# A change to a kernel

A Trainium2 kernel in raw Bass. Each change is traced through the code before it is run; then its result is given, and at the end why.

## The inputs

From the reference program:

~~~python
D_MODEL = 1024
BATCH = 1
SEQ = 512
DEPTH = 2
CHUNK = 64
SUB = 8
EPS = 1e-6
D_FF = 4 * D_MODEL
HALF_MIX = D_MODEL // 2
HG_DK = 128
HG_HEADS = HALF_MIX // 128
HG_DV = HALF_MIX // HG_HEADS
HG_KD = HG_HEADS * HG_DK
HG_VD = HG_HEADS * HG_DV
GLA_HEADS = HALF_MIX // 128
GLA_DV = HALF_MIX // GLA_HEADS
GLA_DK = GLA_DV // 2
GLA_KD = GLA_HEADS * GLA_DK
GLA_VD = GLA_HEADS * GLA_DV
GLA_GATE_RANK = 16
GLA_GATE_TEMP = 16.0
EVEN_SPLITS = (HG_KD, HG_KD, HG_VD, HG_VD, GLA_KD, GLA_KD, GLA_VD, GLA_VD, GLA_GATE_RANK)
EVEN_IN = 2 * HG_KD + 2 * HG_VD + 2 * GLA_KD + 2 * GLA_VD + GLA_GATE_RANK
EVEN_MIX = HG_VD + GLA_VD
MLA_HEADS = D_MODEL // 128
MLA_Q_RANK = 3 * D_MODEL // 8
MLA_KV_RANK = D_MODEL // 4
MLA_NOPE = 128
MLA_ROPE = 64
MLA_V = 128
ODD_SPLITS = (MLA_Q_RANK, MLA_KV_RANK, MLA_ROPE)
ODD_IN = MLA_Q_RANK + MLA_KV_RANK + MLA_ROPE
ROPE_THETA = 10000.0
Q_BLOCK = 128
MAX_POS_OFFSET = 8192
N_EVEN = (DEPTH + 1) // 2
N_ODD = DEPTH // 2
def setup_inputs(seed: int = 0) -> dict:
    key = jax.random.key(seed)
    ks = jax.random.split(key, 18)
    f32 = jnp.float32
    def dense(k, shape):
        return jax.random.normal(k, shape, f32) * shape[-2] ** -0.5
    def gain(k, shape):
        return 1.0 + 0.02 * jax.random.normal(k, shape, f32)
    x = jax.random.normal(ks[0], (BATCH, SEQ, D_MODEL), f32)
    offset = jax.random.randint(ks[1], (BATCH, 1), 0, MAX_POS_OFFSET, dtype=jnp.int32)
    positions = offset + jnp.arange(SEQ, dtype=jnp.int32)[None, :]
    return {
        'x': x,
        'positions': positions,
        'norm_gains': gain(ks[2], (DEPTH, 4, D_MODEL)),
        'ev_w_in': dense(ks[3], (N_EVEN, D_MODEL, EVEN_IN)),
        'hg_lb_table': 0.5 * jax.random.normal(ks[4], (N_EVEN + 1, HG_KD), f32),
        'gla_w_gate': dense(ks[5], (N_EVEN, GLA_GATE_RANK, GLA_KD)),
        'gla_b_gate': 0.1 * jax.random.normal(ks[6], (N_EVEN, GLA_KD), f32),
        'hg_out_norm': gain(ks[7], (N_EVEN, HG_DV)),
        'gla_out_norm': gain(ks[8], (N_EVEN, GLA_DV)),
        'ev_w_out': dense(ks[9], (N_EVEN, EVEN_MIX, D_MODEL)),
        'od_w_in': dense(ks[10], (N_ODD, D_MODEL, ODD_IN)),
        'mla_q_norm': gain(ks[11], (N_ODD, MLA_Q_RANK)),
        'mla_w_uq': dense(ks[12], (N_ODD, MLA_Q_RANK, MLA_HEADS * (MLA_NOPE + MLA_ROPE))),
        'mla_kv_norm': gain(ks[13], (N_ODD, MLA_KV_RANK)),
        'mla_w_ukv': dense(ks[14], (N_ODD, MLA_KV_RANK, MLA_HEADS * (MLA_NOPE + MLA_V))),
        'od_w_out': dense(ks[15], (N_ODD, MLA_HEADS * MLA_V, D_MODEL)),
        'mlp_w1': dense(ks[16], (DEPTH, D_MODEL, D_FF)),
        'mlp_w2': dense(ks[17], (DEPTH, D_FF, D_MODEL)),
    }
def setup_inputs(seed=0):
    import zlib
    import numpy as np
    out = dict(_drawn_inputs(seed))
    spreads = {}
    factors = {'hg_out_norm': 5.228, 'gla_out_norm': 5.345, 'mla_q_norm': 8.0, 'mla_kv_norm': 4.675}
    for name, (base, spread) in spreads.items():
        noise = np.random.default_rng([zlib.crc32(name.encode()), seed]).standard_normal(out[name].shape)
        drawn = base * np.exp(spread * noise) if base else spread * noise
        out[name] = __import__('jax').numpy.asarray(drawn.astype(out[name].dtype))
    for name, factor in factors.items():
        out[name] = (out[name] * factor).astype(out[name].dtype)
    return out
~~~

## The kernel

This version passes the check below. Parts that the changes do not touch are left out, as marked.

~~~python
from contextlib import ExitStack
import concourse.bass as bass
from concourse import mybir
ALU = mybir.AluOpType
ACT = mybir.ActivationFunctionType
F32 = mybir.dt.float32
F32R = mybir.dt.float32r
I32 = mybir.dt.int32
AX_X = mybir.AxisListType.X
P = 128
T = 512
D = 1024
KD = D // P
NT = T // P
F = 4 * D
GROUPS = F // D
EPS = 1e-6
EXP_MAX = -87.0
HEADS = 4
GLA_DK = 64
GATE_RANK = 16
GATE_TEMP = 16.0
LEVELS = 7
PAIRS = 7
Q_RANK_T, KV_RANK_T = 3, 2
MLA_HEADS = 8
NOPE, ROPE, VDIM = 128, 64, 128
SCALE = float(NOPE + ROPE) ** -0.5
MASKED = -1e30
HQ, HF, HI, HG, GQ, GK, GV, GR, GA = 0, 512, 1024, 1536, 2048, 2304, 2560, 3072, 3584
V_LB, V_BG, V_HGN, V_GLN, V_QN, V_KVN, V_ROWS = 64, 72, 74, 75, 76, 79, 81
STAGE, SPLIT = 2, 4
UNIT = KD * P
TWO_PI_A, TWO_PI_B, TWO_PI_C = 6.28125, 0.0019350051879882812, 3.0199159819567e-07
MAGIC = 12582912.0
PI_IN = 3.1415925
def trunk(nc, x, positions, norm_gains, ev_w_in, hg_lb_table, gla_w_gate, gla_b_gate, hg_out_norm,
          gla_out_norm, ev_w_out, od_w_in, mla_q_norm, mla_w_uq, mla_kv_norm, mla_w_ukv, od_w_out,
          mlp_w1, mlp_w2, rope_const, out):
    PACKS = [("gla", 0), ("gla", 1), ("hg", 0), ("hg", 1), ("hg", 2), ("hg", 3)]
    HEAD = [4, 5, 6, 7, 0, 1, 2, 3]
    PACK_OF = [0, 0, 1, 1, 2, 3, 4, 5]
    FIRST = [0, 2, 4, 5, 6, 7]
    def gate_col(o):
        return GR + (HEAD[o] - 4) * P if HEAD[o] >= 4 else HG + HEAD[o] * P
    def key_tiles(p):
        kind, a = PACKS[p]
        if kind == "gla":
            return [(("k", p), GK + a * P), (("q", p), GQ + a * P), (("z", p), None)]
        return [(("f", p), HF + a * P), (("q", p), HQ + a * P)]
    def value_tiles(p):
        kind, a = PACKS[p]
        return [(("v", o), (GV + (HEAD[o] - 4) * P) if kind == "gla" else HI + a * P)
                for o in range(8) if PACK_OF[o] == p]
    GATES = [(), (), (0, 1), (2, 3), (4,), (5,), (6, 7), ()]
    SLOTS = []
    for st in range(8):
        values = value_tiles(st - 1) if 1 <= st < 7 else []
        turned = [(("w", o), None) for (_, o), _ in values]
        keys = key_tiles(st) if st < 6 else []
        gates = [(("g", o), gate_col(o)) for o in GATES[st]]
        todo = values + (keys or gates)[:1] + turned + (keys + gates)[1:]
        items = [(st - 1, lv) for lv in range(LEVELS + 2)] if 1 <= st < 7 else []
        groups = [(o, c) for o in range(8) if PACK_OF[o] == st - 2 for c in range(NT)] if st >= 2 else []
        todo = todo or [(None, None)] * NT
        long_ = [i for i, (tile, col) in enumerate(todo) if col is not None or tile is None]
        n = len(long_)
        for i, (tile, col) in enumerate(todo):
            a, b = (long_.index(i), long_.index(i) + 1) if i in long_ else (0, 0)
            SLOTS.append((tile, col, items[a * len(items) // n:b * len(items) // n],
                          groups[a * len(groups) // n:b * len(groups) // n],
                          st if i == len(todo) - 1 and st < 6 else None))
    SLOTS += [(None, None, [], [], None)] * 4
    OUTPUTS, SQUARES, SUMS, MIXES = [[[] for _ in SLOTS] for _ in range(4)]
    pending = []
    for i, (tile, col, _, groups, _) in enumerate(SLOTS):
        if col is not None or tile is None:
            OUTPUTS[i] = pending
            pending = groups
            for o, c in OUTPUTS[i]:
                if c == NT - 1:
                    SQUARES[i].append(o)
    square_slot = [i for i in range(len(SLOTS)) for _ in SQUARES[i]] + [len(SLOTS) - 2]
    for o in range(8):
        gap = min(square_slot[o + 1] - square_slot[o], 3)
        MIXES[square_slot[o] + gap].append(o)
        SUMS[square_slot[o] + gap - 1].append(o)
    def rows(w, c0, c1):
        return w[:, c0:c1].rearrange("(k p) c -> p k c", p=P)
    units = []
    tile_of_unit = []
    tile_no = {}
    unit_no = {}
    def add_tile(name, unit=None):
        tile_no[name] = len(tile_no)
        if unit is not None:
            tile_of_unit[unit] = tile_no[name]
    def add_unit(name, loads):
        unit_no[name] = len(units)
        units.append(loads)
        tile_of_unit.append(None)
        return unit_no[name]
# ... lines 103 to 106 left out
    for tile, col, *_ in SLOTS:
        if tile is not None:
            add_tile(tile, None if col is None else add_unit(tile, [((KD, P), 0, P, rows(w, col, col + P))]))
    for m in range(KD):
        add_tile(("eo", m), add_unit(("eo", m), [((KD, P), 0, P, rows(ev_w_out[0], m * P, (m + 1) * P))]))
        add_tile(("x2", m))
    def add_mlp(layer):
        for g in range(GROUPS):
            for m in range(2 * KD):
                add_tile(("mlp", layer, g, m), add_unit(("mlp", layer, g, m), None))
# ... lines 117 to 156 left out
    def unit_size(u):
        return UNIT if units[u] is None else units[u][0][0][0] * units[u][0][0][1]
    with ExitStack() as ctx:
        def sb(name, shape, dt=F32, scope=ctx):
            return scope.enter_context(nc.sbuf_tensor(name, shape, dt))
        def sem(name):
            return ctx.enter_context(nc.semaphore(name))
# ... lines 164 to 206 left out
        GATE_SLOTS = 6
# ... lines 208 to 221 left out
        bank = [ctx.enter_context(nc.psum_tensor(f"bank{b}", [P, T], F32)) for b in range(2)]
        pp = [ctx.enter_context(nc.psum_tensor(f"pp{b}", [P, 8, P], F32)) for b in range(2)]
        po = ctx.enter_context(nc.psum_tensor("po", [P, T], F32))
        misc = ctx.enter_context(nc.psum_tensor("misc", [P, T], F32))
# ... lines 226 to 264 left out
        def says(name, s, value):
            read[tile_no[name]] = (s, value)
# ... lines 267 to 281 left out
        says(("ga", 0), ga_ready, 1)
        for (what, i) in [t for t, *_ in SLOTS if t is not None]:
            says((what, i), *{"f": (f_clamped, i - 1), "g": (gate_ready, i + 1), "q": (q_ready, i + 1),
                              "k": (k_ready, i + 1), "z": (z_read, i + 1), "v": (v_raw, i + 1), "w": (v_ready, i + 1)}[what])
        for k in range(KD):
            says(("x2", k), x2_ready, k + 1)
        def wait_read(eng, n):
            eng.wait_ge(*read[n])
        def wait_bank(eng, n, i=None):
            if i is None:
                if n >= 2:
                    wait_read(eng, n - 2)
            else:
                s, value = read[n - 2]
                eng.wait_ge(s, value + KD * (i - 1))
        def wait_tile(eng, n, i=0):
            eng.wait_ge(tile_done, n + 1 + 16 * i)
        def split_high(act, u, i=0):
            if u >= n_units:
                return
            act.wait_ge(stage_in[u % STAGE], loaded[u] + 16 * (16 // STAGE) * i)
            if u >= SPLIT:
                act.wait_ge(tile_done, tile_of_unit[u - SPLIT] + 1 + 16 * i)
            n = unit_size(u)
            nc.scalar.copy(w_hi[:, u % SPLIT, 0:n], stage[:, u % STAGE, 0:n]).then_inc(hi_ready, 1)
        def split_low(dve, u, i=0):
            if u >= n_units:
                return
            dve.wait_ge(hi_ready, u + 1 + 16 * i)
            n = unit_size(u)
            nc.vector.tensor_tensor(w_lo[:, u % SPLIT, 0:n], stage[:, u % STAGE, 0:n],
                                    w_hi[:, u % SPLIT, 0:n].bitcast(F32), ALU.subtract).then_inc(lo_ready, 1)
        AHEAD_HI, AHEAD_LO = SPLIT, SPLIT - 1
        class Chain:
            def __init__(self, eng, s):
                self.eng, self.sem, self.n = eng, s, 0
            def link(self, ins, i=0, per=0):
                self.n += 1
                ins.then_inc(self.sem, 1)
                self.eng.wait_ge(self.sem, self.n + per * i)
        def halves(ap, L):
            return ap.rearrange("p (b h j) -> p b h j", h=2, j=L)
        def gain(layer, n, k):
            c = (layer * 4 + n) * KD + k
            return vec[:, c:c + 1]
# ... lines 327 to 332 left out
            def stage_free(u, i=0):
                if u >= STAGE:
                    sp.wait_ge(hi_ready, u - STAGE + 1 + 16 * i)
                    sp.wait_ge(lo_ready, u - STAGE + 1 + 16 * i)
            def load(u):
                stage_free(u)
                for shape, c0, c1, src in units[u]:
                    size = shape[0] * shape[1]
                    slot = stage[:, u % STAGE, 0:size].rearrange("p (k c) -> p k c", k=shape[0])
                    if c0 is None:
                        dst = slot[:, c1, :].rearrange("p (h c) -> p h c", c=P)
                    else:
                        dst = slot[:, :, c0:c1]
                    sp.dma_start(dst, src).then_inc(stage_in[u % STAGE], 16)
# ... lines 347 to 373 left out
        def _(pool):
# ... lines 375 to 382 left out
            for lv in range(2, LEVELS):
                L = 64 >> lv
# ... lines 385 to 392 left out
            for p in range(len(PACKS)):
                pool.wait_ge(b_ready, p + 1)
                for lv in range(LEVELS + 1):
# ... lines 396 to 398 left out
                    L = 64 >> lv
                    if lv < LEVELS:
                        ref = halves(b_sb[:, :], L)[:, :, 0, L - 1:L]
                    else:
                        L = P // 2
                        ref = halves(b_sb[:, :], L)[:, :, 1, L - 1:L]
                    shape = [P, T // (2 * L), 2 * L]
                    nc.gpsimd.tensor_tensor(dec[:, item % 3, :].rearrange("p (b j) -> p b j", j=2 * L),
                                            b_sb[:, :].rearrange("p (b j) -> p b j", j=2 * L),
                                            ref.to_broadcast(shape), ALU.subtract).then_inc(d_ready, 1)
            pool.wait_ge(mix_ready, 8)
            pool.dma_start(x_tok[:, :, :], x[0].rearrange("(t p) d -> p t d", p=P)).then_inc(x_again, 16)
            pool.wait_ge(y_zero[0], 1)
            ch.link(nc.gpsimd.memset(mask_q[:, :], 0.0))
            ch.link(nc.gpsimd.memset(mask_k[:, :], 0.0))
            nc.gpsimd.memset(mask_q[0:1, 0:P // 2], MASKED).then_inc(consts_ready, 1)
            nc.gpsimd.memset(mask_k[0:1, P // 2:P], 1.0).then_inc(consts_ready, 1)
        @block.scalar
        def _(act):
            ch = Chain(act, act_chain)
            small = [(0, norm_gains.rearrange("l n (k p) -> (l n k) p", p=P)),
                     (V_LB, hg_lb_table.rearrange("r (h p) -> (r h) p", p=P)),
                     (V_BG, gla_b_gate.rearrange("e (k p) -> (e k) p", p=P)),
                     (V_HGN, hg_out_norm), (V_GLN, gla_out_norm),
                     (V_QN, mla_q_norm.rearrange("e (k p) -> (e k) p", p=P)),
                     (V_KVN, mla_kv_norm.rearrange("e (k p) -> (e k) p", p=P))]
            for r, src in small:
                act.dma_start(vrows[r:r + src.shape[0], :], src).then_inc(vec_in, 16)
            act.dma_start(w_gate[:, :], gla_w_gate[0]).then_inc(vec_in, 16)
            act.dma_start(ropec[:, :], rope_const).then_inc(vec_in, 16)
            def inv_rms(src, width, slot, ready):
                ch.link(nc.scalar.activation(rinv[:, slot, :], src, ACT.Ln, bias=eps[:, 0:1], scale=1.0 / width))
                nc.scalar.activation(rinv[:, slot, :], rinv[:, slot, :], ACT.Exp, scale=-0.5).then_inc(ready, 1)
            def pre_norm(j, xs, hs):
                for k in range(KD):
                    act.wait_ge(x_ready, xs + k + 1)
                    if k >= 2:
                        act.wait_ge(sq_used[j], k - 1)
                    nc.scalar.activation(sq[:, k % 2, :], xT[:, k, :], ACT.Square).then_inc(sq_ready[j], 1)
                act.wait_ge(sq_used[j], KD)
                inv_rms(misc[:, :], D, 0, r_ready[j])
                for k in range(KD):
                    act.wait_ge(h_f32, hs + k + 1)
                    nc.scalar.copy(h_hi[:, k, :], tmp[:, k % 2, :]).then_inc(h_high, 1)
            def y_square(j, ys, m):
                act.wait_ge(y_ready[j], ys + m + 1)
                if m >= 2:
                    act.wait_ge(sq_used[j], m - 1)
                nc.scalar.activation(sq[:, m % 2, :], y[:, m, :], ACT.Square).then_inc(sq_ready[j], 1)
            def post_norm(j):
                act.wait_ge(sq_used[j], KD)
                inv_rms(misc[:, :], D, 1, r_ready[j])
            def pump(u, i=0):
                split_high(act, u + AHEAD_HI, i)
            nc.scalar.preload_act_table_set("natural_log_exp_and_others")
            act.wait_ge(consts_ready, 4)
            act.wait_ge(vec_ready, 2)
            nc.scalar.activation(lbt[:, 1:3, :], lbt[:, 1:3, :], ACT.Exp).then_inc(vec_ready, 1)
            for u in range(AHEAD_HI):
                split_high(act, u)
            pre_norm(0, 0, 0)
            n = tile_no[("ga", 0)]
            wait_tile(act, n)
            nc.scalar.copy(ga_t[:, :], bank[n % 2][0:GATE_RANK, :]).then_inc(ga_ready, 1)
            pump(unit_no[("ga", 0)])
            def decay(p, lv):
                s = 1.0 if PACKS[p][0] == "hg" else 1.0 / GATE_TEMP
                item = p * (LEVELS + 2) + lv
                d = dec[:, item % 3, :]
                if lv <= LEVELS:
                    act.wait_ge(d_ready, p * (LEVELS + 1) + lv + 1)
                if lv < LEVELS:
                    v = halves(d, 64 >> lv)
                    nc.scalar.activation(v[:, :, 0, :], v[:, :, 0, :], ACT.Exp, scale=-s).then_inc(e_ready, 1)
                    nc.scalar.activation(v[:, :, 1, :], v[:, :, 1, :], ACT.Exp, scale=s).then_inc(e_ready, 1)
                elif lv == LEVELS:
                    nc.scalar.activation(d, d, ACT.Exp, scale=-s).then_inc(e_ready, 1)
                    if p >= 2:
                        act.wait_ge(state_ready, p - 1)
                    last = b_sb[:, :].rearrange("p (c j) -> p c j", j=P)[:, :, P - 1]
                    nc.scalar.activation(e_last[:, p % 2, :], last, ACT.Exp, scale=s).then_inc(e_ready, 1)
                else:
                    act.wait_ge(xl_ready, item - 2)
                    nc.scalar.activation(d, b_sb[:, :], ACT.Exp, scale=s).then_inc(e_ready, 1)
            def sigmoid(t, clamped, ready):
                act.wait_ge(*clamped)
                ch.link(nc.scalar.activation(t, t, ACT.Exp, scale=-1.0))
                ch.link(nc.scalar.activation(t, t, ACT.Ln, bias=1.0))
                nc.scalar.activation(t, t, ACT.Exp, scale=-1.0).then_inc(ready, 1)
            def evacuate(what, i):
                n = tile_no[(what, i)]
                ps = bank[n % 2][:, :]
                wait_tile(act, n)
                if what in ("q", "k") and i >= 3:
                    act.wait_ge(p_done, NT * FIRST[i - 2])
                if what == "f":
# ... lines 495 to 520 left out
            def head_square(o):
                act.wait_ge(o_done, o + 1)
                if o >= 1:
                    act.wait_ge(o_sum, o)
                    act.wait_ge(mix_ready, o)
                nc.scalar.activation(sq[:, 0, :], po[:, :], ACT.Square).then_inc(o_sq, 1)
                nc.scalar.activation(sq[:, 1, :], po[:, :], ACT.Copy).then_inc(o_read, 1)
            def head_norm(o):
                act.wait_ge(o_sum, o + 1)
                if o >= 1:
                    act.wait_ge(mix_f32, o)
                inv_rms(misc[:, :], P, 0, o_rinv)
            def head_high(o):
                act.wait_ge(mix_f32, o + 1)
                nc.scalar.copy(a_hi[:, HEAD[o], :], sq[:, 1, :]).then_inc(mix_high, 1)
            for i, (tile, col, items, groups, end) in enumerate(SLOTS):
                if tile is not None:
                    evacuate(*tile)
                    if col is not None:
                        pump(unit_no[tile])
                for p, lv in items:
# ... lines 542 to 548 left out
                for o, c in groups:
                    p = PACK_OF[o]
                    if c == 0 and FIRST[p] == o:
                        act.wait_ge(ket_done, p + 1)
                        nc.scalar.activation(ke_t[:, :, :].rearrange("p c d -> p (c d)"), misc[:, 0:(NT - 1) * P],
                                             ACT.Copy).then_inc(ket_ready, 1)
            def linear_out(name, j):
                for m in range(KD):
                    if m >= 1:
                        y_square(j, 0, m - 1)
                    wait_tile(act, tile_no[(name, m)])
                    pump(unit_no[(name, m)])
                y_square(j, 0, KD - 1)
                post_norm(j)
            linear_out("eo", 1)
            pre_norm(2, KD, KD)
            def mlp(layer, j):
                n0, u0 = tile_no[("mlp", layer, 0, 0)], unit_no[("mlp", layer, 0, 0)]
                def group(i, last):
                    for m in range(2 * KD):
                        n = n0 + m
                        wait_tile(act, n, i)
                        if m < KD:
                            if m >= 2:
                                act.wait_ge(hid_f32[layer], m - 1 + KD * i)
                            nc.scalar.activation(sq[:, m % 2, :], bank[n % 2][:, :], ACT.Relu).then_inc(relu_ready[layer], 1)
                        if not last or m < 2 * KD - AHEAD_HI or layer == 0:
                            pump(u0 + m, i)
                        if m < KD:
                            act.wait_ge(hid_f32[layer], m + 1 + KD * i)
                            nc.scalar.copy(a_hi[:, m, :], tmp[:, m % 2, :]).then_inc(hid_high[layer], 1)
                        elif last and m > KD:
                            y_square(j, (GROUPS - 1) * KD, m - KD - 1)
                with act.Fori(0, GROUPS - 1) as i:
                    group(i, False)
                group(GROUPS - 1, True)
                y_square(j, (GROUPS - 1) * KD, KD - 1)
                post_norm(j)
            mlp(0, 3)
            pre_norm(4, 2 * KD, 2 * KD)
            for m in range(5):
                n = tile_no[("oi", m)]
# ... lines 591 to 619 left out
            def q_evacuate(a):
                if a == 1:
                    act.wait_ge(rope_ready, 1)
                for hh in range(2):
                    n = tile_no[("qn", a, hh)]
                    wait_tile(act, n)
                    nc.scalar.activation(qn[:, a % 2, hh, :], bank[n % 2][:, :], ACT.Copy,
                                         scale=SCALE).then_inc(qn_ready, 1)
                pump(unit_no[("qn", a)])
                wait_tile(act, tile_no[("qr", a, 1)])
                pump(unit_no[("qr", a)])
            def att_out(h):
                act.wait_ge(pv_done, h + 1)
                nc.scalar.copy(a_hi[:, h, :], po[:, :]).then_inc(att_high, 1)
            q_evacuate(0)
            for j in range(4 * MLA_HEADS + 2):
                if j % 8 == 0 and j // 8 + 1 < MLA_HEADS // 2:
                    q_evacuate(j // 8 + 1)
                if j < 4 * MLA_HEADS:
                    width = (j % 4 + 1) * P
                    act.wait_ge(nmax_ready, j + 1)
                    nc.scalar.activation(prob[:, j % 3, 0:width], s_bank[j % 3][:, 0:width], ACT.Exp,
                                         bias=stat[:, 0, j:j + 1], accum_out=stat[:, 1, j:j + 1]).then_inc(prob_exp, 1)
                if j >= 6 and j % 4 == 2:
                    att_out(j // 4 - 1)
            att_out(MLA_HEADS - 1)
            linear_out("oo", 5)
            pre_norm(6, 3 * KD, 3 * KD + 5)
            mlp(1, 7)
        @block.vector
        def _(dve):
            ch = Chain(dve, dve_chain)
            def pump(u, i=0):
                split_low(dve, u + AHEAD_LO, i)
            def pre_norm(j, layer, which, hs):
                dve.wait_ge(r_ready[j], 1)
                for k in range(KD + 1):
                    if 2 <= k < KD:
                        dve.wait_ge(h_ready, hs + k - 1)
                    if k < KD:
                        nc.vector.scalar_tensor_tensor(out=tmp[:, k % 2, :], in0=xT[:, k, :], scalar=gain(layer, which, k),
                                                       in1=rinv[:, 0, :], op0=ALU.mult, op1=ALU.mult).then_inc(h_f32, 1)
                    if k >= 1:
                        dve.wait_ge(h_high, hs + k)
                        nc.vector.tensor_tensor(h_lo[:, k - 1, :], tmp[:, (k - 1) % 2, :],
                                                h_hi[:, k - 1, :].bitcast(F32), ALU.subtract).then_inc(h_ready, 1)
                dve.wait_ge(h_ready, hs + KD)
            def post_norm(j, layer, which):
                dve.wait_ge(r_ready[j], 1)
                for k in range(KD):
                    ch.link(nc.vector.scalar_tensor_tensor(out=y[:, k, :], in0=y[:, k, :], scalar=gain(layer, which, k),
                                                           in1=rinv[:, 1, :], op0=ALU.mult, op1=ALU.mult))
                    nc.vector.tensor_tensor(xT[:, k, :], xT[:, k, :], y[:, k, :], ALU.add).then_inc(x_ready, 1)
            dve.wait_ge(vec_done, 1)
            nc.vector.tensor_copy(vec[:, :], misc[:, 0:V_ROWS]).then_inc(vec_ready, 1)
            dve.wait_ge(vec_ready, 1)
            t0, t1 = vec[:, V_LB:V_LB + HEADS], vec[:, V_LB + HEADS:V_LB + 2 * HEADS]
            ch.link(nc.vector.tensor_tensor(lbt[:, 0, :], t0, t1, ALU.max))
            ch.link(nc.vector.tensor_tensor(lbt[:, 1, :], t0, lbt[:, 0, :], ALU.subtract))
            nc.vector.tensor_tensor(lbt[:, 2, :], t1, lbt[:, 0, :], ALU.subtract).then_inc(vec_ready, 1)
            dve.wait_ge(vec_ready, 3)
            ch.link(nc.vector.tensor_tensor(lbt[:, 0, :], lbt[:, 1, :], lbt[:, 2, :], ALU.add))
            ch.link(nc.vector.reciprocal(lbt[:, 3, :], lbt[:, 0, :]))
            ch.link(nc.vector.tensor_tensor(lbt[:, 4, :], lbt[:, 1, :], lbt[:, 3, :], ALU.mult))
            ch.link(nc.vector.tensor_scalar(lbt[:, 5, :], lbt[:, 4, :], -1.0, 1.0, ALU.mult, ALU.add))
            for b in range(2):
                nc.vector.memset(pp[b][:, 0, :], 0.0).then_inc(p_zero, 1)
            for k in range(KD):
                n = tile_no[("x", k)]
                wait_tile(dve, n)
                nc.vector.tensor_copy(xT[:, k, :], bank[n % 2][:, :]).then_inc(x_ready, 1)
            for u in range(AHEAD_LO):
                split_low(dve, u)
            pre_norm(0, 0, 0, 0)
            wait_tile(dve, tile_no[("ga", 0)])
            pump(unit_no[("ga", 0)])
            def decayed(p, lv):
                item = p * (LEVELS + 2) + lv
                q, k, e, x_ = qs[p % 3], ks[p % 3], dec[:, item % 3, :], xls[p % 2]
                done = p * (2 * LEVELS + 3) + 2 * lv
                dve.wait_ge(e_ready, done + 2 if lv <= LEVELS else done + 1)
                if lv < LEVELS:
                    L = 64 >> lv
                    nc.vector.tensor_tensor(halves(x_[:, lv, :], L)[:, :, 0, :], halves(k, L)[:, :, 0, :],
                                            halves(e, L)[:, :, 0, :], ALU.mult)
                    nc.vector.tensor_tensor(halves(x_[:, lv, :], L)[:, :, 1, :], halves(q, L)[:, :, 1, :],
                                            halves(e, L)[:, :, 1, :], ALU.mult).then_inc(xl_ready, 1)
                elif lv == LEVELS:
                    if p >= 1:
                        dve.wait_ge(ket_done, p)
                    nc.vector.tensor_tensor(ke[:, :], k, e, ALU.mult).then_inc(xl_ready, 1)
                else:
                    if p >= 2:
                        dve.wait_ge(o_done, FIRST[p - 1])
                    nc.vector.tensor_tensor(qes[p % 2], q, e, ALU.mult).then_inc(xl_ready, 1)
            def clamp(what, i):
                n = tile_no[(what, i)]
                wait_tile(dve, n)
                if what == "f":
                    dve.wait_ge(b_ready, i)
                    nc.vector.tensor_scalar(t_f[:, :], bank[n % 2][:, :], EXP_MAX, None, ALU.max).then_inc(f_clamped, 1)
                else:
                    dve.wait_ge(f_gate, 2)
                    if i >= 1:
                        dve.wait_ge(gate_ready, i)
                    nc.vector.tensor_scalar(t_g[:, :], bank[n % 2][:, :], EXP_MAX, None, ALU.max).then_inc(g_clamped, 1)
# ... lines 726 to 745 left out
            def cumulate(p):
                dve.wait_ge(f_log, p + 1)
                dve.wait_ge(f_gate, p + 1)
                for c in range(NT):
                    s = slice(c * P, (c + 1) * P)
                    ins = nc.vector.tensor_tensor_scan(b_sb[:, s], ones[:, :], t_f[:, s], 0.0, ALU.mult, ALU.add)
                ins.then_inc(b_ready, 1)
            def head_gate(o):
                dve.wait_ge(o_rinv, o + 1)
                g = V_HGN if HEAD[o] < 4 else V_GLN
                ch.link(nc.vector.scalar_tensor_tensor(out=sq[:, 1, :], in0=sq[:, 1, :], scalar=vec[:, g:g + 1],
                                                       in1=rinv[:, 0, :], op0=ALU.mult, op1=ALU.mult))
                dve.wait_ge(gate_ready, o + 1)
                nc.vector.tensor_tensor(sq[:, 1, :], sq[:, 1, :], y[:, o % GATE_SLOTS, :], ALU.mult).then_inc(mix_f32, 1)
            def head_low(o):
                dve.wait_ge(mix_high, o + 1)
                nc.vector.tensor_tensor(a_lo[:, HEAD[o], :], sq[:, 1, :], a_hi[:, HEAD[o], :].bitcast(F32),
                                        ALU.subtract).then_inc(mix_ready, 1)
            def update_state(p):
                dve.wait_ge(kv_done, p + 1)
                kv = misc[:, 0:(NT - 1) * P].rearrange("p (c d) -> p c d", c=NT - 1)
                ch.link(nc.vector.tensor_copy(state[:, 0, :], kv[:, 0, :]))
                for cc in range(1, NT - 1):
                    ins = nc.vector.scalar_tensor_tensor(
                        out=state[:, cc, :], in0=state[:, cc - 1, :], scalar=e_last[:, p % 2, cc:cc + 1],
                        in1=kv[:, cc, :], op0=ALU.mult, op1=ALU.add)
                    if cc < NT - 2:
                        ch.link(ins)
                ins.then_inc(state_ready, 1)
            def group(o, c):
# ... lines 776 to 783 left out
                nc.vector.tensor_reduce(a_sb[:, idx % 4, :], pm.rearrange("p (l t) -> p t l", l=PAIRS),
                                        AX_X, ALU.add).then_inc(a_ready, 1)
                if c == 1 and FIRST[PACK_OF[o]] == o:
                    update_state(PACK_OF[o])
            for i, (tile, col, items, groups, end) in enumerate(SLOTS):
                if tile is not None:
                    if tile[0] in "fg":
                        clamp(*tile)
                    if col is not None:
                        wait_tile(dve, tile_no[tile])
                        pump(unit_no[tile])
# ... lines 795 to 797 left out
                for p, lv in items:
                    decayed(p, lv)
                if end is not None:
                    cumulate(end)
                for o in MIXES[i]:
# ... lines 803 to 805 left out
            def linear_out(name, j):
                for m in range(KD):
                    n = tile_no[(name, m)]
                    wait_tile(dve, n)
                    nc.vector.tensor_copy(y[:, m, :], bank[n % 2][:, :]).then_inc(y_ready[j], 1)
                    pump(unit_no[(name, m)])
                    if name == "eo":
                        n = tile_no[("x2", m)]
                        wait_tile(dve, n)
                        nc.vector.tensor_copy(xT[:, m, :], bank[n % 2][:, :]).then_inc(x2_ready, 1)
            def mlp(layer, j):
# ... lines 817 to 819 left out
                def group(i, last):
                    for m in range(2 * KD):
# ... lines 822 to 828 left out
                        else:
                            wait_tile(dve, n, i)
                            nc.vector.tensor_tensor(y[:, m - KD, :], y[:, m - KD, :], bank[n % 2][:, :],
                                                    ALU.add).then_inc(y_ready[j], 1)
                        if not last or m < 2 * KD - AHEAD_LO or layer == 0:
                            pump(u0 + m, i)
                        if m < KD:
# ... lines 836 to 838 left out
                with dve.Fori(0, GROUPS - 1) as i:
                    group(i, False)
                group(GROUPS - 1, True)
            linear_out("eo", 1)
            dve.wait_ge(x2_ready, KD)
            post_norm(1, 0, 1)
            pre_norm(2, 0, 2, KD)
            mlp(0, 3)
            post_norm(3, 0, 3)
            pre_norm(4, 1, 0, 2 * KD)
            dve.wait_ge(pos_in, 16)
            ch.link(nc.vector.tensor_copy(ang[:, :], pos_i))
# ... lines 851 to 885 left out
            def rotate(n_plain, n_swapped, scale, dst, ready, done):
                wait_tile(dve, n_plain)
                nc.vector.scalar_tensor_tensor(out=dst, in0=bank[n_plain % 2][:, :], scalar=scale, in1=cosd[:, :],
                                               op0=ALU.mult, op1=ALU.mult).then_inc(rot_read, 1)
                wait_tile(dve, n_swapped)
                if done:
                    dve.wait_ge(ready, done)
                nc.vector.scalar_tensor_tensor(out=ang[:, :], in0=bank[n_swapped % 2][:, :], scalar=scale, in1=sind[:, :],
                                               op0=ALU.mult, op1=ALU.mult).then_inc(rot_read, 1)
                wait_read(dve, n_swapped)
                nc.vector.tensor_tensor(dst, dst, ang[:, :], ALU.add).then_inc(ready, 1)
# ... lines 897 to 911 left out
            def q_evacuate(a):
                wait_tile(dve, tile_no[("qn", a, 1)])
                pump(unit_no[("qn", a)])
                rotate(tile_no[("qr", a, 0)], tile_no[("qr", a, 1)], SCALE, qr[:, a % 2, :], qr_ready, a)
                pump(unit_no[("qr", a)])
            def att_out(h):
                dve.wait_ge(att_high, h + 1)
                nc.vector.tensor_tensor(a_lo[:, h, :], po[:, :], a_hi[:, h, :].bitcast(F32),
                                        ALU.subtract).then_inc(att_ready, 1)
            dve.wait_ge(rope_ready, 1)
            q_evacuate(0)
            for j in range(4 * MLA_HEADS + 2):
                if j % 8 == 0 and j // 8 + 1 < MLA_HEADS // 2:
                    q_evacuate(j // 8 + 1)
                if j < 4 * MLA_HEADS:
                    width = (j % 4 + 1) * P
                    dve.wait_ge(s_done, j + 1)
                    nc.vector.tensor_reduce(stat[:, 0, j:j + 1], s_bank[j % 3][:, 0:width], AX_X, ALU.max,
                                            negate=True).then_inc(nmax_ready, 1)
                if 1 <= j <= 4 * MLA_HEADS:
                    i = j - 1
# ... lines 933 to 937 left out
                if j >= 2:
# ... lines 939 to 941 left out
                    nc.vector.tensor_copy(p_t[:, 0:qb + 1, qb * P:(qb + 1) * P],
                                          t_bank[i % 2][:, 0:qb + 1, :]).then_inc(pt_ready, 1)
                if j >= 6 and j % 4 == 2:
                    att_out(j // 4 - 1)
            att_out(MLA_HEADS - 1)
            linear_out("oo", 5)
            post_norm(5, 1, 1)
            pre_norm(6, 1, 2, 3 * KD + 5)
            mlp(1, 7)
            post_norm(7, 1, 3)
# ... lines 952 to 956 left out
        def _(pe):
            def mm3(dst, wh, wl, xh, xl_, first, last):
                nc.tensor.matmul(dst, wh, xl_, start=first, stop=False)
                nc.tensor.matmul(dst, wl, xh, start=False, stop=False)
                return nc.tensor.matmul(dst, wh, xh, start=False, stop=last)
            def slot(u, cols):
                n = unit_size(u)
                return (w_hi[:, u % SPLIT, 0:n].rearrange("p (k c) -> p k c", c=cols),
                        w_lo[:, u % SPLIT, 0:n].rearrange("p (k c) -> p k c", c=cols))
            def feature_tile(u, n, src_hi, src_lo, ready=None, base=0, i=None, kt=KD, k0=0, cols=P, c0=0, width=P, order=None):
                wh, wl = slot(u, cols)
                pe.wait_ge(lo_ready, u + 1 + (0 if i is None else 16 * (i - 1)))
                wait_bank(pe, n, i)
                for j, k in enumerate(order or range(kt)):
                    if ready is not None:
                        pe.wait_ge(ready, base + j + 1)
                    c = slice(c0, c0 + width)
                    ins = mm3(bank[n % 2][0:width, :], wh[:, k, c], wl[:, k, c], src_hi[:, k0 + k, :],
                              src_lo[:, k0 + k, :], j == 0, j == kt - 1)
                ins.then_inc(tile_done, 1)
            def sum_squares(j, k, total=KD, dst=misc, first=None, last=None):
                pe.wait_ge(sq_ready[j], k + 1)
                nc.tensor.matmul(dst[:, :], ones[:, :], sq[:, k % 2, :], start=(k == 0 if first is None else first),
                                 stop=(k == total - 1 if last is None else last)).then_inc(sq_used[j], 1)
            def norm_sums(j):
                for k in range(KD):
                    sum_squares(j, k)
# ... lines 984 to 997 left out
            def project(tile, col):
                n = tile_no[tile]
                what, i = tile
                if what == "z":
                    pe.wait_ge(ga_ready, 1)
                    wait_bank(pe, n)
                    nc.tensor.matmul(bank[n % 2][:, :], w_gate[:, i * P:(i + 1) * P], ga_t[:, :], start=True,
                                     stop=True).then_inc(tile_done, 1)
                    return
                if what == "w":
# ... lines 1008 to 1015 left out
            def head_rows(o):
                w_ = P if HEAD[o] < 4 else GLA_DK
                first = (o - FIRST[PACK_OF[o]]) * w_
                return slice(first, first + w_)
            def pairs(o, c):
                p, idx, r, s = PACK_OF[o], o * NT + c, head_rows(o), slice(c * P, (c + 1) * P)
# ... lines 1022 to 1026 left out
                for lv in range(2):
                    L = 64 >> lv
                    for b in range(0, P, 2 * L):
                        nc.tensor.matmul(pp[idx % 2][b:b + L, 0, b + L:b + 2 * L], xls[p % 2][r, lv, c * P + b:c * P + b + L],
                                         xls[p % 2][r, lv, c * P + b + L:c * P + b + 2 * L], start=True, stop=True)
                for lv in range(2, LEVELS):
                    nc.tensor.matmul(pp[idx % 2][:, lv - 1, :], xls[p % 2][r, lv, s], xls[p % 2][r, lv, s],
                                     start=True, stop=True)
                nc.tensor.matmul(pp[idx % 2][:, PAIRS - 1, :], ks[p % 3][r, s], qs[p % 3][r, s], start=True,
                                 stop=True).then_inc(p_done, 1)
            def outputs(o, c):
                p, idx, r, s = PACK_OF[o], o * NT + c, head_rows(o), slice(c * P, (c + 1) * P)
# ... lines 1039 to 1042 left out
                pe.wait_ge(a_ready, idx + 1)
                ins = nc.tensor.matmul(po[:, s], vbuf[:, o % 4, s], a_sb[:, idx % 4, :], start=True, stop=(c == 0))
                if c >= 1:
                    pe.wait_ge(state_ready, p + 1)
                    ins = nc.tensor.matmul(po[:, s], state[r, c - 1, :], qes[p % 2][r, s], start=False, stop=True)
                if c == NT - 1:
                    ins.then_inc(o_done, 1)
            misc_read = []
            def head_sum(o):
                pe.wait_ge(o_sq, o + 1)
                pe.wait_ge(*misc_read[-1])
                misc_read.append((o_rinv, o + 1))
                nc.tensor.matmul(misc[:, :], ones[:, :], sq[:, 0, :], start=True, stop=True).then_inc(o_sum, 1)
            def transpose_keys(p):
                pe.wait_ge(xl_ready, (p + 1) * (LEVELS + 2))
                if misc_read:
                    pe.wait_ge(*misc_read[-1])
                misc_read.append((ket_ready, p + 1))
                for c in range(NT - 1):
                    ins = nc.tensor.transpose(misc[:, c * P:(c + 1) * P], ke[:, c * P:(c + 1) * P], ident[:, :])
                ins.then_inc(ket_done, 1)
            def chunk_states(p):
                heads = [o for o in range(8) if PACK_OF[o] == p]
                pe.wait_ge(ket_ready, p + 1)
                pe.wait_ge(v_ready, heads[-1] + 1)
                pe.wait_ge(*misc_read[-1])
                misc_read.append((state_ready, p + 1))
                for c in range(NT - 1):
                    s = slice(c * P, (c + 1) * P)
                    for o in heads:
                        r = head_rows(o)
                        ins = nc.tensor.matmul(misc[r, s], ke_t[:, c, r], vbuf[:, o % 4, s], start=True, stop=True)
                ins.then_inc(kv_done, 1)
            for i, (tile, col, items, groups, end) in enumerate(SLOTS):
# ... lines 1077 to 1089 left out
            def linear_out(name, j, ready):
# ... lines 1091 to 1103 left out
                sum_squares(j, KD - 1)
            def mlp(layer, j, hs):
                n0, u0 = tile_no[("mlp", layer, 0, 0)], unit_no[("mlp", layer, 0, 0)]
                def group(g, i=None, last=False):
                    n, u = n0 + 2 * KD * g, u0 + 2 * KD * g
                    for m in range(KD):
                        feature_tile(u + m, n + m, h_hi, h_lo, h_ready if g == 0 and m == 0 else None, hs, i)
                    for m in range(KD, 2 * KD):
                        ready = hid_ready[layer] if m == KD else None
                        feature_tile(u + m, n + m, a_hi, a_lo, ready, KD * (g if i is None else i), i)
                        if last and m > KD:
                            sum_squares(j, m - KD - 1)
# ... lines 1116 to 1150 left out
            def project_q(a):
                for what in ("qn", "qr"):
                    for hh in range(2):
                        feature_tile(unit_no[(what, a)], tile_no[(what, a, hh)], h_hi, h_lo,
                                     h_ready if a == 0 else None, 3 * KD + 2, kt=Q_RANK_T, cols=2 * P, c0=hh * P)
            def scores(j):
# ... lines 1157 to 1169 left out
                nc.tensor.matmul(dst[:, width - P:width], mask_q[:, :], mask_k[:, :], start=False,
                                 stop=True).then_inc(s_done, 1)
            def transposes(j):
                pe.wait_ge(prob_ready, j + 1)
                if j >= 2:
                    pe.wait_ge(pt_ready, j - 1)
                for kb in range(j % 4 + 1):
                    ins = nc.tensor.transpose(t_bank[j % 2][:, kb, :], prob[:, j % 3, kb * P:(kb + 1) * P], ident[:, :])
                ins.then_inc(pt_done, 1)
            def values(h):
                pe.wait_ge(pt_ready, 4 * h + 4)
                if h >= 1:
                    pe.wait_ge(att_ready, h)
                for kb in range(NT):
                    ins = nc.tensor.matmul(po[:, kb * P:T], v_tok[:, kb, h * P:(h + 1) * P], p_t[:, kb, kb * P:T],
                                           start=(kb == 0), stop=(kb == NT - 1))
                ins.then_inc(pv_done, 1)
# ... lines 1187 to 1213 left out
_INS = ["x", "positions", "norm_gains", "ev_w_in", "hg_lb_table", "gla_w_gate", "gla_b_gate", "hg_out_norm",
        "gla_out_norm", "ev_w_out", "od_w_in", "mla_q_norm", "mla_w_uq", "mla_kv_norm", "mla_w_ukv", "od_w_out",
        "mlp_w1", "mlp_w2"]
def kernel(**inputs):
# ... lines 1218 to 1222 left out
    rope_const = np.stack([np.tile(inv_freq, 4), np.tile(sign, 2)], axis=1).astype(np.float32)
# ... lines 1224 to 1226 left out
    args = [nc.dram_tensor(n, a.shape, mybir.dt.from_np(a.dtype), kind="ExternalInput").ap() for n, a in arrays.items()]
    out = nc.dram_tensor("out_0", (1, T, D), F32, kind="ExternalOutput").ap()
# ... lines 1229 to 1232 left out
~~~

## The check

Each version is built for the chip and then run in the instruction-level simulator with its race detector on. The run must end, and the outputs must be finite and agree with the reference within bounds. A version can fail by a data race, a semaphore race, a deadlock, NaN or inf, wrong values, a read of memory that it has not written, or a refusal by the build. The simulator fills memory that was never written with NaN and refuses most reads of bytes that still belong to an earlier tile.

## Change 1, to the kernel above

~~~diff
--- before.py
+++ after.py
@@ -52,17 +52,19 @@
         kind, a = PACKS[p]
         return [(("v", o), (GV + (HEAD[o] - 4) * P) if kind == "gla" else HI + a * P)
                 for o in range(8) if PACK_OF[o] == p]
-    GATES = [(), (), (0, 1), (2, 3), (4,), (5,), (6, 7), ()]
+    GATES = [(), (), (0, 1), (2, 3), (), (4,), (5,), (6, 7)]
     SLOTS = []
     for st in range(8):
         values = value_tiles(st - 1) if 1 <= st < 7 else []
         turned = [(("w", o), None) for (_, o), _ in values]
         keys = key_tiles(st) if st < 6 else []
         gates = [(("g", o), gate_col(o)) for o in GATES[st]]
-        todo = values + (keys or gates)[:1] + turned + (keys + gates)[1:]
+        first = (keys or gates)[:1]
+        todo = values + first + turned + [t for t in gates + keys if t not in first]
         items = [(st - 1, lv) for lv in range(LEVELS + 2)] if 1 <= st < 7 else []
         groups = [(o, c) for o in range(8) if PACK_OF[o] == st - 2 for c in range(NT)] if st >= 2 else []
-        todo = todo or [(None, None)] * NT
+        if st == 7:
+            todo += [(None, None)] * 2
         long_ = [i for i, (tile, col) in enumerate(todo) if col is not None or tile is None]
         n = len(long_)
         for i, (tile, col) in enumerate(todo):
@@ -429,17 +431,24 @@
             def inv_rms(src, width, slot, ready):
                 ch.link(nc.scalar.activation(rinv[:, slot, :], src, ACT.Ln, bias=eps[:, 0:1], scale=1.0 / width))
                 nc.scalar.activation(rinv[:, slot, :], rinv[:, slot, :], ACT.Exp, scale=-0.5).then_inc(ready, 1)
-            def pre_norm(j, xs, hs):
+            def pre_norm(j, xs, hs, split_first=False):
                 for k in range(KD):
                     act.wait_ge(x_ready, xs + k + 1)
                     if k >= 2:
                         act.wait_ge(sq_used[j], k - 1)
                     nc.scalar.activation(sq[:, k % 2, :], xT[:, k, :], ACT.Square).then_inc(sq_ready[j], 1)
+                    if split_first and k == KD // 2:
+                        split_high(act, 0)
                 act.wait_ge(sq_used[j], KD)
                 inv_rms(misc[:, :], D, 0, r_ready[j])
+                if split_first:
+                    split_high(act, 1)
+                    split_high(act, 2)
                 for k in range(KD):
                     act.wait_ge(h_f32, hs + k + 1)
                     nc.scalar.copy(h_hi[:, k, :], tmp[:, k % 2, :]).then_inc(h_high, 1)
+                if split_first:
+                    split_high(act, 3)
             def y_square(j, ys, m):
                 act.wait_ge(y_ready[j], ys + m + 1)
                 if m >= 2:
@@ -454,9 +463,7 @@
             act.wait_ge(consts_ready, 4)
             act.wait_ge(vec_ready, 2)
             nc.scalar.activation(lbt[:, 1:3, :], lbt[:, 1:3, :], ACT.Exp).then_inc(vec_ready, 1)
-            for u in range(AHEAD_HI):
-                split_high(act, u)
-            pre_norm(0, 0, 0)
+            pre_norm(0, 0, 0, split_first=True)
             n = tile_no[("ga", 0)]
             wait_tile(act, n)
             nc.scalar.copy(ga_t[:, :], bank[n % 2][0:GATE_RANK, :]).then_inc(ga_ready, 1)
@@ -688,9 +695,10 @@
                 n = tile_no[("x", k)]
                 wait_tile(dve, n)
                 nc.vector.tensor_copy(xT[:, k, :], bank[n % 2][:, :]).then_inc(x_ready, 1)
-            for u in range(AHEAD_LO):
-                split_low(dve, u)
+            split_low(dve, 0)
+            split_low(dve, 1)
             pre_norm(0, 0, 0, 0)
+            split_low(dve, 2)
             wait_tile(dve, tile_no[("ga", 0)])
             pump(unit_no[("ga", 0)])
             def decayed(p, lv):
~~~

### Trace

1. The hunks in order.
   - Gate schedule: `GATES` moves g4 to stage 5, g5 to stage 6, and g6 and g7 to stage 7. `todo` puts gates before the remaining keys, and stage 7 gets two empty slots. This alters `SLOTS` and everything derived from it: tile and unit numbers, bank parity, `items`, `groups`, `OUTPUTS`, `SQUARES`, `SUMS`, `MIXES`.
   - Scalar `pre_norm`: gains `split_first`, which places `split_high` of units 0 to 3 inside it. It touches `stage`, `w_hi`, `hi_ready`, `stage_in`.
   - Scalar prologue: the loop of four `split_high` calls is removed.
   - Vector prologue: `split_low` of units 0 and 1 stays before `pre_norm`, and unit 2 goes after it. It touches `w_lo`, `lo_ready`.

2. Do the moved splits deadlock? Scalar performs `split_high(act, 0)` after square 4, which needs `x_ready` 5. Vector finishes all eight x copies before `split_low(dve, 0)`, so that count arrives. Squares 5 to 7 and the sums depend on `sq_used` from the tensor engine, not on a split. Scalar then does `split_high(act, 1)`, giving `hi_ready` 2, and Vector's `split_low(dve, 1)` passes.

   Unit 2 reuses stage slot 0. `stage_free(2)` needs `hi_ready` 1 and `lo_ready` 1, and both come before Scalar's `split_high(act, 2)` has to finish. Vector then enters `pre_norm` and Scalar makes its `h_hi` copies. Unit 3's load needs `hi_ready` 2 and `lo_ready` 2, already given. `split_low(dve, 2)` needs `hi_ready` 3, given before the copies. The ga pumps then run units 4 and 3 in order. Counts stay in unit order on one engine each, so this hunk closes.

3. The slots by hand, with long ones (a column or empty) marked L.
   - Stage 0: 0 k0 L, 1 q0 L, 2 z0.
   - Stage 1: 3 v0 L, 4 v1 L, 5 k1 L, 6 w0, 7 w1, 8 q1 L, 9 z1.
   - Stage 2: 10 v2 L, 11 v3 L, 12 f2 L, 13 w2, 14 w3, 15 g0 L, 16 g1 L, 17 q2 L.
   - Stage 3: 18 v4 L, 19 f3 L, 20 w4, 21 g2 L, 22 g3 L, 23 q3 L.
   - Stage 4: 24 v5 L, 25 f4 L, 26 w5, 27 q4 L.
   - Stage 5: 28 v6 L, 29 f5 L, 30 w6, 31 g4 L, 32 q5 L.
   - Stage 6: 33 v7 L, 34 g5 L, 35 w7.
   - Stage 7: 36 g6 L, 37 g7 L, 38 and 39 empty L. Then 40 to 43 empty.

4. Does any head need its gate before the gate is made? The last outputs fall one long slot after the last group, so squares fall at 15, 18, 22, 24, 28, 33, 36, 40. With `gap = min(..., 3)`, `MIXES` falls at 18, 21, 24, 27, 31, 36, 39, 42. Gates are at 15, 16, 21, 22, 31, 34, 36, 37. The tightest is head 4: gate and mix both at slot 31. Vector runs `clamp(*tile)` at the head of the slot and the mix after it, and Scalar evacuates the tile before its other work there, so `gate_ready` 5 precedes `dve.wait_ge(gate_ready, o + 1)`. The gate order closes.

5. How are groups and items spread in stage 6? It has two long slots, so `a * len(groups) // n` gives 0, 2, 4. Slot 33 has (6,0) and (6,1), and slot 34 has (6,2) and (6,3). The nine items of pack 5 split at 0, 4, 9, so slot 33 has levels 0 to 3. Before the change, stage 6 was v7, g6, w7, g7 with three long slots: slot 33's counterpart had only (6,0) and levels 0 to 2. No other stage puts c=0 and c=1 of a pack's first head into one slot: stage 2 starts 0, 1; stage 3 starts 0, 1; stage 4 starts 0, 1; stages 5 and 7 have one group each.

6. Is that combination satisfiable? Vector's `group(6, 1)` meets `if c == 1 and FIRST[PACK_OF[o]] == o`, since `FIRST[4]` is 6, and runs `update_state(4)`, which begins `dve.wait_ge(kv_done, p + 1)`, that is `kv_done` 5. The tensor engine raises it at the end of `chunk_states(4)`, which begins `pe.wait_ge(ket_ready, p + 1)`, that is 5. The position of that call is left out, but the wait is inside the function, so the position does not matter.

7. Who raises `ket_ready` 5? Scalar does, in slot 33, in the `for o, c in groups` loop at (6,0), which stands after `for p, lv in items`. Scalar must therefore get through the items of slot 33, levels 0 to 3 of pack 5, first. The opening of `decay(5, 3)` waits `d_ready` at 5·8 + 3 + 1 = 44.

8. Who raises `d_ready` 44? GpSimd does, by the subtraction into `dec[:, item % 3, :]` with item 5·9 + 3 = 48, slot 0. Slot 0 last held item 45, which is level 0 of pack 5. Its consumer is Vector's `decayed(5, 0)`, whose second multiply raises `xl_ready`. The wait guarding this reuse is among the lines left out before the subtraction. Scalar's own reuse of the ring, `act.wait_ge(xl_ready, item - 2)`, shows the count: item 48 needs `xl_ready` 46, which only `decayed(5, 0)` supplies. Without such a wait the three-deep ring would be overwritten while still read. Items 45, 46 and 47 need only counts 43 to 45 from pack 4, so three items could run without Vector; the fourth cannot.

9. Where does Vector run `decayed(5, 0)` relative to the groups? Slot 33's items are in `for p, lv in items: decayed(p, lv)`. The group call is in a left-out part of the same loop. There are three left-out lines before the items, and three after `for o in MIXES[i]:`, which must hold that head's low part. The groups therefore fit before the items, not after. On that placement Vector reaches `update_state(4)` with `xl_ready` still at 45 (five packs of nine).

10. The cycle is then: Vector in `update_state(4)` waits `kv_done` 5; the tensor engine waits `ket_ready` 5; Scalar waits `d_ready` 44; GpSimd waits `xl_ready` 46; and Vector would raise that only after leaving `update_state(4)`. The Trainium skill's architecture page says engines have independent instruction streams meeting only through semaphores, and its PSUM page calls the Vector and Scalar queues strict FIFO, so neither engine can jump ahead to the line that would free the other. In the old split Scalar had three items in that slot and `update_state(4)` fell in the next one, so the chain ended.

11. Remaining places. Key tiles keep their relative order, so `f_clamped`, `q_ready` and `k_ready` counts still match `says`. The two empty stage 7 slots carry single groups, and pack 5's c=0 and c=1 fall at 36 and 37. g6 and g7 reuse `y` slots 0 and 1, whose heads 0 and 1 mix at 18 and 21. Nothing there comes before slot 33.

12. Weighing: the prologue hunks and the gate order hold. Slot 33 closes a four-engine wait cycle that does not depend on timing. The remaining doubt is the left-out position of Vector's group call and the left-out GpSimd wait, both strongly constrained by the printed lines. The forecast is that the run stops with every engine waiting, before any output is written.

Verdict before the run: it deadlocks (chance of passing: 8 in 100).

### Result

The version passed the check.

## Why change 1 passed

A near version deadlocked:

~~~text
DeadlockException: Deadlock detected!
simulate(): machine quiescent with 21 timeline(s) still parked — deadlock:
  core 0 I-1143: parked on SemWait { wait: SyncWait { sync_type: semaphore, id: 178, ant_name: Some("mix_f32"), wait_mode: sem_ge_imm, wait_value: Some(4), wait_reg: None }, receive_overhead_ns: 8 }
  core 0 I-129: parked on SemWait { wait: SyncWait { sync_type: semaphore, id: 113, ant_name: Some("lo_ready"), wait_mode: sem_ge_imm, wait_value: Some(24), wait_reg: None }, receive_overhead_ns: 0 }
[cut]
~~~

From that version to this one (the hunks that bear on the fault; 4 others are left out):

~~~diff
--- before.py
+++ after.py
@@ -53,5 +53,5 @@
         return [(("v", o), (GV + (HEAD[o] - 4) * P) if kind == "gla" else HI + a * P)
                 for o in range(8) if PACK_OF[o] == p]
-    GATES = [(), (), (0, 1), (2,), (3,), (4,), (5,), (6, 7)]
+    GATES = [(), (), (0, 1), (2, 3), (), (4,), (5,), (6, 7)]
     SLOTS = []
     for st in range(8):
@@ -60,5 +60,6 @@
         keys = key_tiles(st) if st < 6 else []
         gates = [(("g", o), gate_col(o)) for o in GATES[st]]
-        todo = values + (keys or gates)[:1] + turned + (keys + gates)[1:]
+        first = (keys or gates)[:1]
+        todo = values + first + turned + [t for t in gates + keys if t not in first]
         items = [(st - 1, lv) for lv in range(LEVELS + 2)] if 1 <= st < 7 else []
         groups = [(o, c) for o in range(8) if PACK_OF[o] == st - 2 for c in range(NT)] if st >= 2 else []
~~~

Gate order against head order is where this could most easily have broken. `head_gate` has Vector wait `dve.wait_ge(gate_ready, o + 1)`, and the same engine issues the gate's `clamp`, which must therefore come earlier in Vector's slot order.

In the near version, g3 stood after q4 at slot 27. Head 3's square falls in slot 23, and `min(..., 3)` puts its mix in slot 26. Vector waits there for `gate_ready` 4, which needs the clamp one slot later. Both messages fit. `mix_f32` 4 is what `head_high(3)`, or `head_norm(4)`, waits for (likely Scalar). `lo_ready` 24 needs the split of unit 23, which Vector pumps in g3's slot if ga is unit 0, as the prologue's split order indicates.

Here `GATES` has `(2, 3)` in stage 3, and `gates + keys` puts g3 at slot 22, before head 3's mix at 27. Gates 0 to 7 fall at 15, 16, 21, 22, 31, 34, 36, 37 and mixes at 18, 21, 24, 27, 31, 36, 39, 42. The tightest is head 4, where `clamp(*tile)` at the top of slot 31 precedes the mix.

The deciding rule, from the code: an engine's wait cannot be met by work queued behind it on that engine.

On a chip. No chip run of this version is shown, and a pass in the simulator leaves that open.

The trace in hindsight. Step 9 went wrong: "The groups therefore fit before the items, not after." The position of Vector's group call is not printed, and counting missing lines does not establish it. Step 10 built its four-engine cycle on that placement and on an unprinted GpSimd wait, and step 12 called both "strongly constrained". The run ended, so the cycle as stated does not exist. It also ended with the race detector on, which supports step 8's guard on the `dec` ring, so the placement in step 9 is the likelier false edge, though neither line is printed.

What is printed does not settle the point. Slot 33 really holds (6,0) and (6,1) with levels 0 to 3, but the printed Vector loop shows no group call at all, and lines are left out both before `decayed` and after `for o in MIXES[i]:`. The printed lines thus leave a wait chain that closes only by assumption.

Step 4 tested the fault that the near version had, and its gate and mix slots recount correctly. Steps 2 and 11 stand.

To carry over. When tiles move in a hand-built slot schedule, list for each head the slot of its gate and the slot of its mix on the engine that both produces and waits. A wait cycle found on the way counts only if every edge of it is printed.
